# A change to a kernel

A Trainium2 kernel in raw Bass. Each change is traced through the code before it is run; then its result is given, and at the end why.

## The inputs

From the reference program:

~~~python
D_MODEL = 2048
BATCH = 1
SEQ = 256
DEPTH = 2
MIX_WIDTH = D_MODEL
RET_WIDTH = D_MODEL // 4
RET_HEAD_DIM = 128
RET_HEADS = RET_WIDTH // RET_HEAD_DIM
RET_CHUNK = 128
RWKV_WIDTH = D_MODEL // 4
RWKV_HEAD_DIM = 64
RWKV_HEADS = RWKV_WIDTH // RWKV_HEAD_DIM
RWKV_DECAY_RANK = max(32, int(round(1.8 * D_MODEL ** 0.5 / 32)) * 32)
RWKV_A_RANK = max(32, int(round(1.8 * D_MODEL ** 0.5 / 32)) * 32)
RWKV_V_RANK = max(32, int(round(1.3 * D_MODEL ** 0.5 / 32)) * 32)
RWKV_GATE_RANK = max(32, int(round(0.6 * D_MODEL ** 0.8 / 32)) * 32)
RWKV_GN_EPS = 64e-5
NSA_WIDTH = MIX_WIDTH - RET_WIDTH - RWKV_WIDTH
NSA_HEAD_DIM = 64
NSA_HEADS = NSA_WIDTH // NSA_HEAD_DIM
NSA_KV_GROUPS = 4
NSA_KV_WIDTH = NSA_KV_GROUPS * NSA_HEAD_DIM
CMP_BLOCK = 32
CMP_STRIDE = 16
CMP_HIDDEN = 4 * NSA_HEAD_DIM
SLC_BLOCK = 64
SLC_TOPK = 16
WINDOW = 512
Q_BLOCK = 128
ROPE_THETA = 10000.0
MLP_HIDDEN = 4 * D_MODEL
RMS_EPS = 1e-6
NEG_INF = -1e30
FORCED_SCORE = 1e9
~~~

The reference program's inputs, by name, type and shape:

~~~text
x: float32 [1, 256, 2048]
ln1_g: float32 [2, 2048]
w_in: float32 [2, 2048, 6640]
w_in_vres: float32 [1, 2048, 64]
rwkv_mix: float32 [2, 1984]
rwkv_vres_mix: float32 [1, 64]
rwkv_w0: float32 [2, 512]
rwkv_w2: float32 [2, 96, 512]
rwkv_a0: float32 [2, 512]
rwkv_a2: float32 [2, 96, 512]
rwkv_v0: float32 [1, 512]
rwkv_v2: float32 [1, 64, 512]
rwkv_g2: float32 [2, 256, 512]
rwkv_k_k: float32 [2, 512]
rwkv_k_a: float32 [2, 512]
rwkv_r_k: float32 [2, 8, 64]
rwkv_ln_g: float32 [2, 512]
rwkv_ln_b: float32 [2, 512]
nsa_q_norm: float32 [2, 64]
nsa_k_norm: float32 [2, 3, 64]
nsa_cmp_pe: float32 [2, 2, 32, 64]
nsa_cmp_k_w1: float32 [2, 2048, 256]
nsa_cmp_k_w2: float32 [2, 256, 64]
nsa_cmp_v_w1: float32 [2, 2048, 256]
nsa_cmp_v_w2: float32 [2, 256, 64]
w_out: float32 [2, 2048, 2048]
ln2_g: float32 [2, 2048]
w_up: float32 [2, 2048, 8192]
w_down: float32 [2, 8192, 2048]
~~~

## The kernel

This version passes the check below. Parts that the changes do not touch are left out, as marked.

~~~python
import concourse.bass as bass
from concourse import mybir
from contextlib import ExitStack
D, T, DEPTH = 2048, 256, 2
KT = D // 128
N_IN, N_CMP, N_OUT, N_GRP = 53, 4, 16, 4
LAYER_SLABS = N_IN + N_CMP + N_OUT + N_GRP * 32
SLABS = DEPTH * LAYER_SLABS
RING = 4
HALF = KT // 2
RW_R, RW_K, RW_V, RW_W, RW_A, RW_G, RW_X = 0, 4, 8, 12, 13, 14, 16
RT_Q, RT_K, RT_V, RT_G = 17, 21, 25, 29
NS_Q, NS_KS, NS_KW, NS_KC, NS_VC, NS_VS, NS_VW = 33, 41, 43, 45, 47, 49, 51
# ... lines 14 to 16 left out
for _n, _w in [("g1", 16), ("g2", 16), ("mix", 17), ("w0", 4), ("a0", 4), ("v0", 4), ("kk", 4), ("ka", 4), ("rk", 4),
               ("lng", 4), ("lnb", 4), ("kn_c", 1), ("ng", 6), ("pe_k", 16), ("pe_v", 16)]:
# ... lines 19 to 23 left out
for _n, _w in [("ident", 128), ("one_d", 128), ("blk_mean", 128), ("blk_sum", 128), ("one_h", 128), ("rot_r", 128),
               ("rot_n", 128), ("cos_r", 256), ("sin_r", 256), ("cos_n", 256), ("sin_n", 256), ("cos_c", 16), ("sin_c", 16),
               ("decay", 1024), ("causal", 256), ("cmp_add", 32), ("cmp_vis", 32), ("rw_mask", 256), ("lev", 768),
# ... lines 27 to 31 left out
NLW = 2560
# ... lines 33 to 35 left out
def hybrid_trunk(nc, slabs, x_in, vecs, consts, small, cmpw, out, v_first, dbg=None):
    f32, f32r = mybir.dt.float32, mybir.dt.float32r
    ACT, ALU, AX = mybir.ActivationFunctionType, mybir.AluOpType, mybir.AxisListType
    ctx = ExitStack()
    with ctx:
# ... lines 41 to 49 left out
        PB = base[0]
        BLK_t = nc.alloc_sbuf_tensor_at("cmp_blocks", [128, 2 * 16 * 120], f32r, offset=PB)
        P_t = place("proj", N_IN * T)
        F1_t = place("act_f1", KT * 2 * T, f32r, PB)
        U_t = place("act_up", KT * 2 * T, f32r, PB + 32768)
        LW_t = place("lowrank_w", NLW, at=PB + N_IN * T * 4)
        base[0] = PB + 65536
        raw_t = place("raw", RING * KT * 128)
        RBB = base[0]
        hi_t = place("w_hi", 4 * HALF * 128, f32r)
        lo_t = place("w_lo", 4 * HALF * 128, f32r)
        RB = nc.alloc_sbuf_tensor_at("scratch_b", [128, 8192], f32, offset=RBB)
        bc_t = place("bcopy", 2 * T)
# ... lines 63 to 73 left out
        ST_t = place("state", 256)
# ... lines 75 to 79 left out
        P = P_t[:, :].rearrange("p (k t) -> p k t", t=T)
        def con(name):
            return CM_t[:, CON[name][0]:CON[name][1]]
        def vec(l, name, i=0):
            c = l * NVEC + VEC[name][0] + i
            return VV_t[:, c:c + 1]
        def eps(i):
            return EPS_t[:, i:i + 1]
        E_RMS, E_KK, E_GN, E_LN8 = 0, 1, 2, 3
        PS_t = ctx.enter_context(nc.psum_tensor("banks", [128, 8, 512], f32))
        HID = P_t[:, NS_KC * T:(NS_KC + 4) * T]
        HT = HID[:, 512:1024]
        GL = SN_t[:, 0:96]
        SQ = P_t[:, RT_Q * T:RT_Q * T + 4 * T]
# ... lines 94 to 102 stand in the diff
            return RB[:, 512 * (u % 3):512 * (u % 3) + 512]
        UN = [(qt, tt, br) for qt in range(8) for tt in range(2) for br in range(2)]
        def bankc(j, w):
            return PS_t[:, j, 0:w]
        sems = {}
        def sem(name):
            if name not in sems:
# ... lines 110 to 118 left out
        stat_mm, stat_ln, rstd_ready = sem("stat_mm"), sem("stat_ln"), sem("rstd_ready")
        out_done, const_ready = sem("out_done"), sem("const_ready")
        dchain, achain = sem("dve_chain"), sem("act_chain")
        PER = dict(ks_ready=2, blk_sum=4, blk_hi=2, blk_lo=2, hid_ready=1, gelu_e=1, hv_ready=1, cmp_mm=1,
                   kc_sq=1, kc_ready=1, kc_mm=1, kc_rstd=1, kc_done=1,
                   nz=1, n_sq=3, n_mm=3, n_rstd=3, n_g=3, n_cos=3, n_sum=3, n_ln=3, n_rope=3, nv_t=1, nv_ev=1, ng_t=1, ng_e=1, ng_done=1,
                   cs_mm=2, cs_ready=2, cs_max=2, cs_exp=2, cs_p=2, cs_t=2, cs_ev=2,
# ... lines 126 to 133 stand in the diff
            return ins.then_inc(sem(name), 1)
        def need(eng, name, l, k=None):
            eng.wait_ge(sem(name), (PER[name] if k is None else k) + l * PER[name])
        def J_in(l): return l * LAYER_SLABS
        def J_qk(l): return J_in(l) + 4
        def J_cmp(l): return J_qk(l) + 12
        def J_rw(l): return J_cmp(l) + N_CMP
# ... lines 141 to 161 left out
        def _(sp):
# ... lines 163 to 165 left out
            def load(s, i):
                dst = raw_t[:, (s % RING) * KT * 128:(s % RING + 1) * KT * 128]
                src = slabs[s, :, :] if isinstance(i, int) else slabs[bass.ds(i * 4 + s, 1), :, :].rearrange("a p n -> (a p) n")
                sp.dma_start(dst, src).then_inc(raw_in[s % RING], 16)
# ... lines 170 to 186 left out
        def _(pool):
            def square(k, n, i, first):
# ... lines 189 to 193 left out
                else:
                    pool.tensor_tensor(acc_t[:, :], acc_t[:, :], psq_t[:, :], ALU.add).then_inc(pool_acc, 1)
# ... lines 196 to 208 left out
        def _(act):
            acount = [0]
            def link(ins):
                acount[0] += 1
                ins.then_inc(achain, 1)
                act.wait_ge(achain, acount[0])
            def split_hi(s, i):
                act.wait_ge(raw_in[s % RING], i * 16 + 16 * (s // RING + 1))
                for a in range(2):
# ... lines 218 to 220 left out
                    act.activation(hi_t[:, (h % 4) * 1024:(h % 4) * 1024 + 1024],
                                   raw_t[:, (s % RING) * 2048 + a * 1024:(s % RING) * 2048 + a * 1024 + 1024],
                                   ACT.Copy).then_inc(hi_ready, 1)
            def phase(J0, count, evac_hi, w=T, ahead=0, peel=1, aux=None):
                def body(n, s, i):
# ... lines 226 to 230 left out
                    act.activation(bc_t[:, (s % 2) * T:(s % 2) * T + w], PS_t[:, s % RING, w:2 * w], ACT.Copy).then_inc(bc_ready, 1)
# ... lines 232 to 238 left out
            def x_hi_step(nm, l, gname, dst):
                def f(n, i):
                    act.wait_ge(xg_ready, i * 4 + (16 * (nm - 1) + n + 1))
                    act.activation(dyn(dst, n * 512, 2048, i, 256), t_t[:, :], ACT.Copy).then_inc(x_hi, 1)
                return f
            def u_hi_step(l, g):
                def f(n, i):
                    act.wait_ge(up_sq, i * 4 + (64 * l + 16 * g + n + 1))
                    act.activation(dyn(U_t, n * 512, 2048, i, 256), sq_t[:, :], ACT.Copy).then_inc(u_hi, 1)
# ... lines 248 to 299 left out
            def nsa(l):
                act.wait_ge(half_done, 2 * J_out(l))
                up(act.activation(RG, P_t[:, RT_G * T:(RT_G + 4) * T], ACT.Exp, scale=-1.0), "r_gate")
                need(act, "nv_t", l)
                for tt in range(2):
                    ins = act.activation(P_t[:, NS_VS * T + 512 * tt:NS_VS * T + 512 * tt + 512], bankc(2 + tt, 512), ACT.Copy)
# ... lines 306 to 310 left out
                for b in range(2):
                    ins = act.activation(RSQ[:, 512 * b:512 * b + 512], bankc(4 + b, 512), ACT.Square)
                up(ins, "r_sq")
                for tt in range(2):
                    need(act, "cs_t", l, tt + 1)
                    up(act.activation(PC[:, 256 * tt:256 * tt + 256], PS_t[:, 6 + tt, 0:256], ACT.Copy), "cs_ev")
                need(act, "r_mm", l)
                for b in range(2):
                    ins = act.activation(RSQ[:, 512 * b:512 * b + 512], bankc(2 + b, 512), ACT.Ln, bias=eps(E_RMS))
                link(ins)
                up(act.activation(RSQ, RSQ, ACT.Exp, scale=-0.5), "r_rstd")
                def exps(u):
                    tt, w = UN[u][1], 128 * (UN[u][1] + 1)
                    need(act, "s_max", l, u + 1)
                    S = SB(u)
                    mx = MX[:, 8 * (u % 4):8 * (u % 4) + 8]
                    for h in range(2):
                        ins = act.activation(S[:, h * w:(h + 1) * w], S[:, h * w:(h + 1) * w], ACT.Exp, bias=mx[:, h:h + 1],
                                             accum_out=mx[:, 2 + h:3 + h])
                    up(ins, "s_exp")
                def evac(u):
# ... lines 332 to 336 left out
                    up(act.activation(PTB[:, 512 * (u % 2):512 * (u % 2) + n], PS_t[:, 2 + u % 2, 0:n], ACT.Copy), "p_ev")
                def ohi(v):
                    qt, tt = v // 2, v % 2
                    need(act, "o_mm", l, v + 1)
                    up(act.activation(F0_t[:, (M_NS + qt) * 512 + tt * 128:(M_NS + qt) * 512 + tt * 128 + 128],
                                      PS_t[:, 4 + v % 2, 0:128], ACT.Copy), "o_hi")
                for u in range(32 + 2):
                    if u < 32:
                        exps(u)
                    if u == 1:
                        need(act, "r_fin", l)
                        F = F0_t[:, M_RT * 512:(M_RT + 4) * 512].rearrange("p (k c) -> p k c", c=512)
                        up(act.activation(F[:, :, 0:256], RO.rearrange("p (k t) -> p k t", t=256), ACT.Copy), "r_hi")
# ... lines 350 to 353 left out
            def rwkv(l):
                need(act, "w_mix", l)
                if l == 0:
                    act.dma_start(v_first, P_t[:, RW_V * T:(RW_V + 4) * T]).then_inc(sem("vf_out"), 16)
                else:
                    act.dma_start(VF_t, v_first).then_inc(sem("vf_in"), 16)
                up(act.activation(P[:, RW_W, :], P[:, RW_W, :], ACT.Tanh), "w_tw")
                up(act.activation(P_t[:, RW_G * T:(RW_G + 2) * T], P_t[:, RW_G * T:(RW_G + 2) * T], ACT.Sigmoid), "w_xg")
                need(act, "w_lr", l)
                for b, (dst, bias) in enumerate([(0, "w0"), (1024, "a0"), (2048, "v0")][:3 if l else 2]):
                    for c in range(4):
                        ins = act.activation(RB[:, dst + 256 * c:dst + 256 * c + 256], PS_t[:, 2 * b + c // 2, (c % 2) * 256:(c % 2) * 256 + 256],
                                             ACT.Sigmoid, bias=vec(l, bias, c))
                up(ins, "w_e")
                for b in range(2):
                    ins = act.activation(PD[:, 512 * b:512 * b + 512], bankc(6 + b, 512), ACT.Copy)
                up(ins, "w_g")
                need(act, "w_scan", l)
                act.activation(PD[:, 3072:4096], PD[:, 2048:3072], ACT.Exp, scale=-KAPPA)
                act.activation(PD[:, 4096:5120], PD[:, 2048:3072], ACT.Exp, scale=KAPPA)
                up(act.activation(PD[:, 5120:6144], RB[:, 0:1024], ACT.Exp, scale=-KAPPA), "w_pow")
                need(act, "w_kk", l)
                up(act.activation(RB[:, 4096:5120], RB[:, 3072:4096], ACT.Square), "w_kk2")
                need(act, "w_kmax", l)
                link(act.activation(RB[:, 4096:5120], RB[:, 4096:5120], ACT.Ln, scale=65536.0))
# ... lines 379 to 403 stand in the diff
                    link(act.activation(RB[:, 7184:7192], RB[:, 7176:7184], ACT.Ln, scale=1.0 / 64, bias=eps(E_GN)))
                    up(act.activation(RB[:, 7184:7192], RB[:, 7184:7192], ACT.Exp, scale=-0.5), "w_yrs")
                    need(act, "w_yb", l, tt + 1)
                    F = F0_t[:, M_RW * 512:(M_RW + 4) * 512].rearrange("p (k c) -> p k c", c=512)
                    up(act.activation(F[:, :, tt * 128:tt * 128 + 128], RB[:, 6144:6656].rearrange("p (k t) -> p k t", t=128), ACT.Copy), "w_hi")
            act.wait_ge(vec_in, 16)
            act.wait_ge(x_in_s, 64)
            for n in range(KT):
                act.activation(F0_t[:, n * 512:n * 512 + 256], X_t[:, n * T:(n + 1) * T], ACT.Copy, scale=vec(0, "g1", n)).then_inc(x_hi, 1)
# ... lines 413 to 415 left out
            for l in range(DEPTH):
                if l:
                    act.wait_ge(half_done, 2 * J_in(l))
                act.dma_start(LW_t[:, :], small[l, :, :]).then_inc(sem("small_in"), 16)
# ... lines 420 to 441 left out
        def _(dve):
            dcount = [0]
            def link(ins):
                dcount[0] += 1
                ins.then_inc(dchain, 1)
                dve.wait_ge(dchain, dcount[0])
            def split_lo(s, i, a):
# ... lines 449 to 451 left out
                dve.tensor_tensor(lo_t[:, c:c + 1024], raw_t[:, (s % RING) * 2048 + a * 1024:(s % RING) * 2048 + a * 1024 + 1024],
                                  hi_t[:, c:c + 1024].bitcast(f32), ALU.subtract).then_inc(lo_ready, 1)
            def dyn(t, c, k, i, w):
                return t[:, c:c + w] if isinstance(i, int) else t[:, bass.ds(i * k + c, w)]
            def phase(J0, count, evac, w=T, ahead=0, peel=1, aux=None):
                def body(n, s, i):
# ... lines 458 to 463 left out
                    dve.tensor_tensor(s_t[:, 0:w], PS_t[:, s % RING, 0:w], bc_t[:, (s % 2) * T:(s % 2) * T + w], ALU.add).then_inc(sum_ready, 1)
# ... lines 465 to 471 left out
            def proj_evac(tile):
                def f(n, i):
                    dve.tensor_tensor(dyn(P_t, (tile + n) * T, 4 * T, i, T), s_t[:, :], rstd_t[:, :], ALU.mult).then_inc(evac_done, 1)
# ... lines 475 to 479 left out
            def up_evac(l, g):
                def f(n, i):
# ... lines 482 to 486 left out
                    dve.tensor_tensor(dyn(U_t, n * 512 + 256, 2048, i, 256), sq_t[:, :], dyn(U_t, n * 512, 2048, i, 256).bitcast(f32),
                                      ALU.subtract).then_inc(evac_done, 1)
                return f
            def x_evac(nm, l, gname, dst, norm):
                def f(n, i):
# ... lines 492 to 494 left out
                    if norm:
# ... lines 496 to 499 left out
                        dve.tensor_tensor(dyn(dst, n * 512 + 256, 2048, i, 256), t_t[:, :], dyn(dst, n * 512, 2048, i, 256).bitcast(f32),
                                          ALU.subtract).then_inc(evac_done, 1)
                return f
            def blocks(l):
                def aux(n, i):
# ... lines 505 to 507 left out
                    if n == 0:
                        for g in range(4):
                            r = slice(64 * (g % 2), 64 * (g % 2) + 64)
                            src = cols(P_t[r, :], i, (NS_KC + g // 2) * T, 2 * T, T)
# ... lines 512 to 554 left out
            def gelu(l):
                H = HID[:, 0:240]
                def aux(n, i):
# ... lines 558 to 567 left out
                    if n == 3:
                        for ht in range(2):
                            for pg in range(2):
                                src = HID[:, 256 + 120 + 60 * ht + 30 * pg:256 + 120 + 60 * ht + 30 * pg + 30].rearrange("p (h n) -> p h n", n=15)
# ... lines 572 to 639 left out
            def nsa(l):
# ... lines 641 to 676 left out
                def maxes(u):
# ... lines 678 to 682 left out
                    S = SB(u)
# ... lines 684 to 690 left out
                def probs(u):
# ... lines 692 to 694 left out
                    S = SB(u)
# ... lines 696 to 698 left out
                    for h in range(2):
                        ins = dve.tensor_scalar(S[:, h * w:(h + 1) * w], S[:, h * w:(h + 1) * w], mx[:, 6 + h:7 + h], None, ALU.mult)
                    up(ins, "s_p")
                def olo(v):
# ... lines 703 to 705 left out
                    up(dve.tensor_tensor(F0_t[:, c + 256:c + 384], PS_t[:, 4 + v % 2, 0:128], F0_t[:, c:c + 128].bitcast(f32), ALU.subtract), "o_lo")
                need(dve, "r_gate", l)
                link(dve.tensor_scalar(RG, RG, 1.0, None, ALU.add))
                link(dve.reciprocal(RG, RG))
                link(dve.tensor_tensor(RG, RG, P_t[:, RT_G * T:(RT_G + 4) * T], ALU.mult))
                need(dve, "r_sq", l)
                for b in range(2):
                    ins = dve.tensor_tensor(RO[:, 512 * b:512 * b + 512], bankc(4 + b, 512), RG[:, 512 * b:512 * b + 512], ALU.mult)
# ... lines 714 to 718 left out
                for u in range(32 + 3):
                    if u == 3:
                        need(dve, "r_hi", l)
                        F = F0_t[:, M_RT * 512:(M_RT + 4) * 512].rearrange("p (k c) -> p k c", c=512)
                        up(dve.tensor_tensor(F[:, :, 256:512], RO.rearrange("p (k t) -> p k t", t=256), F[:, :, 0:256].bitcast(f32),
                                             ALU.subtract), "r_lo")
# ... lines 725 to 730 left out
            def rwkv(l):
                need(dve, "o_lo", l)
                for c in range(4):
                    ins = dve.tensor_scalar(RB[:, 3072 + 256 * c:3328 + 256 * c], P[:, RW_K + c, :], vec(l, "kk", c), None, ALU.mult)
                up(ins, "w_kk")
                need(dve, "w_e", l)
                for c in range(4):
                    ins = dve.tensor_tensor_scan(PD[:, 2048 + 256 * c:2304 + 256 * c], con("scan"), RB[:, 256 * c:256 * c + 256], 0.0, ALU.mult, ALU.add)
                link(ins)
                up(dve.tensor_tensor(RB[:, 0:1024], PD[:, 2048:3072], RB[:, 0:1024], ALU.subtract), "w_scan")
                V, K, R_ = P_t[:, RW_V * T:(RW_V + 4) * T], P_t[:, RW_K * T:(RW_K + 4) * T], P_t[:, RW_R * T:(RW_R + 4) * T]
                if l:
                    dve.wait_ge(sem("vf_in"), 16)
                    link(dve.tensor_tensor(PD[:, 6144:7168], VF_t, V, ALU.subtract))
                    link(dve.tensor_tensor(PD[:, 6144:7168], PD[:, 6144:7168], RB[:, 2048:3072], ALU.mult))
                    link(dve.tensor_tensor(V, V, PD[:, 6144:7168], ALU.add))
                for c in range(4):
                    ins = dve.tensor_scalar(PD[:, 6144 + 256 * c:6400 + 256 * c], RB[:, 1024 + 256 * c:1280 + 256 * c], 1.0, vec(l, "ka", c), ALU.subtract, ALU.mult)
                link(ins)
                link(dve.scalar_tensor_tensor(out=K, in0=PD[:, 6144:7168], scalar=1.0, in1=K, op0=ALU.add, op1=ALU.mult))
                for c in range(4):
                    ins = dve.scalar_tensor_tensor(out=PD[:, 6144 + 256 * c:6400 + 256 * c], in0=P[:, RW_R + c, :], scalar=vec(l, "rk", c), in1=P[:, RW_K + c, :],
                                                   op0=ALU.mult, op1=ALU.mult)
                up(ins, "w_rk")
                need(dve, "w_kkmm", l)
                for b in range(2):
                    ins = dve.tensor_scalar(RB[:, 4096 + 512 * b:4608 + 512 * b], bankc(b, 512), 1e-24, None, ALU.max)
                up(ins, "w_kmax")
                need(dve, "w_pow", l)
                need(dve, "w_kmax", l)
                dve.tensor_copy(WC_t[:, :].rearrange("p (c k) -> p c k", k=4),
                                PD[:, 3072:4096].rearrange("p (c k t) -> p c k t", k=4, t=64)[:, :, :, 63])
                link(dve.tensor_tensor(R_, R_, PD[:, 3072:4096], ALU.mult))
                link(dve.tensor_tensor(K, K, PD[:, 4096:5120], ALU.mult))
                need(dve, "w_krs", l)
                link(dve.tensor_tensor(RB[:, 3072:4096], RB[:, 3072:4096], RB[:, 4096:5120], ALU.mult))
                link(dve.tensor_tensor(RB[:, 1024:2048], RB[:, 1024:2048], RB[:, 3072:4096], ALU.mult))
                dve.tensor_tensor(RB[:, 1024:2048], RB[:, 1024:2048], PD[:, 4096:5120], ALU.mult)
                link(dve.scalar_tensor_tensor(out=RB[:, 3072:4096], in0=RB[:, 3072:4096], scalar=-1.0, in1=PD[:, 5120:6144], op0=ALU.mult, op1=ALU.mult))
                need(dve, "w_bmm", l)
                for b in range(2):
                    ins = dve.tensor_tensor(PD[:, 1024 + 512 * b:1536 + 512 * b], bankc(2 + b, 512), V[:, 512 * b:512 * b + 512], ALU.mult)
# ... lines 773 to 826 stand in the diff
                        link(dve.tensor_tensor(SN_t[:, :], PS_t[:, 2, 0:256], ST_t[:, :], ALU.add))
# ... lines 828 to 846 stand in the diff
                    link(dve.tensor_tensor(YO, YO, PD[:, 1024:2048].rearrange("p (c t) -> p c t", t=T)[:, :, tsl], ALU.add))
                    up(dve.tensor_tensor(YO, YO, PD[:, 0:1024].rearrange("p (c t) -> p c t", t=T)[:, :, tsl], ALU.mult), "w_yb")
                    need(dve, "w_hi", l, tt + 1)
                    F = F0_t[:, M_RW * 512:(M_RW + 4) * 512].rearrange("p (k c) -> p k c", c=512)
                    up(dve.tensor_tensor(F[:, :, 256 + tt * 128:384 + tt * 128], YO, F[:, :, tt * 128:tt * 128 + 128].bitcast(f32), ALU.subtract), "w_lo")
                need(dve, "w_lo", l)
            dve.memset(EPS_t[:, E_RMS:E_RMS + 1], 1e-6)
# ... lines 854 to 859 left out
            for n in range(KT):
                dve.wait_ge(x_hi, n + 1)
                dve.scalar_tensor_tensor(out=F0_t[:, n * 512 + 256:n * 512 + 512], in0=X_t[:, n * T:(n + 1) * T], scalar=vec(0, "g1", n),
                                         in1=F0_t[:, n * 512:n * 512 + 256].bitcast(f32), op0=ALU.mult, op1=ALU.subtract).then_inc(x_lo, 1)
                if n % 4 == 3:
                    split_lo(n // 8, 0, n // 4 % 2)
            for l in range(DEPTH):
# ... lines 867 to 871 left out
                phase(J_rw(l), 13, proj_evac(RW_R), aux=norms(l))
                phase(J_rw(l) + 13, 4, proj_evac(RW_R + 13), peel=0, aux=gelu(l))
# ... lines 874 to 888 left out
        def _(pe):
# ... lines 890 to 917 left out
            def stats(nm):
                def f():
                    pe.wait_ge(pool_acc, 16 * (nm + 1))
                    pe.matmul(PS_t[:, 4, 0:T], con("one_d"), acc_t[:, :], start=True, stop=True).then_inc(stat_mm, 1)
                return f
            def mm(o, a, b, start=True, stop=True):
                return pe.matmul(o, a, b, start=start, stop=stop, skip_group_check=True)
# ... lines 925 to 974 left out
            def nsa(l):
# ... lines 976 to 1007 left out
                def scores(u):
# ... lines 1009 to 1012 left out
                    for h in range(2):
                        r = slice(64 * h, 64 * h + 64)
                        ins = mm(PS_t[:, u % 2 + 6 * h, 0:w], P[r, NS_Q + qt, 128 * tt:128 * tt + 128],
                                 P[r, NS_KS + 2 * br + qt // 4, 0:w])
                    up(ins, "s_mm")
                def transposes(u):
# ... lines 1019 to 1025 left out
                    S = SB(u)
                    for j in range(2 * (tt + 1)):
                        ins = pe.transpose(PS_t[:, 2 + u % 2, 128 * j:128 * j + 128], S[:, 128 * j:128 * j + 128], con("ident"))
                    up(ins, "p_t")
                def values(u):
# ... lines 1031 to 1034 left out
                    if u % 2 == 0:
# ... lines 1036 to 1040 left out
                        mm(O, RA[:, 512 + 512 * (qt // 4) + 128 * (qt % 4):640 + 512 * (qt // 4) + 128 * (qt % 4)],
                           PC[:, 256 * tt + 128 * (qt // 4):256 * tt + 128 * (qt // 4) + 128], start=True, stop=False)
                    for h in range(2):
                        g = 2 * (qt // 4) + h
                        for kt in range(tt + 1):
                            V = P_t[:, NS_VS * T + 512 * kt + 256 * br + 64 * g:NS_VS * T + 512 * kt + 256 * br + 64 * g + 64]
                            ins = mm(O[64 * h:64 * h + 64, :], V, PTB[:, 512 * (u % 2) + 128 * (h * (tt + 1) + kt):512 * (u % 2) + 128 * (h * (tt + 1) + kt) + 128],
# ... lines 1048 to 1061 left out
            def rwkv(l):
# ... lines 1063 to 1065 left out
                w2, a2, v2 = (LW_t[:, LW[n][0]:LW[n][1]] for n in ("w2", "a2", "v2"))
                for b, (w, src) in enumerate([(w2, RW_W), (a2, RW_A), (v2, RW_X)][:3 if l else 2]):
                    for c in range(4):
                        mm(PS_t[:, 2 * b + c // 2, (c % 2) * 256:(c % 2) * 256 + 256], w[:, 128 * c:128 * c + 128], P[:, src, :], start=c % 2 == 0)
                need(pe, "w_xg", l)
                for c in range(4):
                    for k in range(2):
                        g2 = LW_t[:, LW["g2"][0] + 512 * k + 128 * c:LW["g2"][0] + 512 * k + 128 * c + 128]
                        ins = mm(PS_t[:, 6 + c // 2, (c % 2) * 256:(c % 2) * 256 + 256], g2, P[:, RW_G + k, :], start=c % 2 == 0 and k == 0, stop=k == 1)
# ... lines 1075 to 1077 left out
                for b in range(2):
                    ins = mm(bankc(b, 512), con("blk_sum"), RB[:, 4096 + 512 * b:4608 + 512 * b])
                up(ins, "w_kkmm")
                need(pe, "w_rk", l)
                for b in range(2):
                    ins = mm(bankc(2 + b, 512), con("blk_sum"), PD[:, 6144 + 512 * b:6656 + 512 * b])
                up(ins, "w_bmm")
# ... lines 1085 to 1168 stand in the diff
                            mm(o, BT[r, hs], TA[r, 512 + 64 * h:576 + 64 * h], start=h < 2, stop=False)
# ... lines 1170 to 1180 stand in the diff
                def F0(k):
                    return F0_t[:, 512 * k:512 * k + 512]
                phase(J_in(l), 4, F0, x_lo if l == 0 else evac_done, J_down(l - 1, N_GRP - 1) if l else 0, after_first=stats(2 * l))
                phase(J_qk(l), 12, F0, None, 0)
                for kv in range(2):
                    def blk(k, kv=kv):
                        return BLK_t[:, 1920 * kv + 120 * k:1920 * kv + 120 * k + 120]
# ... lines 1188 to 1204 left out
def _constants():
# ... lines 1206 to 1208 left out
    c["ident"] = np.eye(128)
# ... lines 1210 to 1237 left out
    c["rw_mask"] = np.concatenate([same & (p[:, None] < p[None, :]), same & (p[:, None] <= p[None, :])], 1).astype(float)
    c["lev"] = np.concatenate([((p[None, :] >> s) % 2 == 1) & ((p[:, None] >> s) == (p[None, :] >> s) - 1) for s in range(6)], 1).astype(float)
# ... lines 1240 to 1310 left out
~~~

## The check

Each version is built for the chip and then run in the instruction-level simulator with its race detector on. The run must end, and the outputs must be finite and agree with the reference within bounds. A version can fail by a data race, a semaphore race, a deadlock, NaN or inf, wrong values, a read of memory that it has not written, or a refusal by the build. The simulator fills memory that was never written with NaN and refuses most reads of bytes that still belong to an earlier tile.

## Change 1, to the kernel above

~~~diff
--- before.py
+++ after.py
@@ -94,9 +94,14 @@
         DIF = P_t[:, NS_VS * T:NS_VS * T + 4 * T]
         PD = P_t[:, RT_Q * T:]
         VF_t = PD[:, 7168:8192]
-        BD, TA, TB, PP, NM = RB[:, 4096:6144], RB[:, 0:1024], RB[:, 2048:3072], RB[:, 6144:7168], RB[:, 7168:8192]
-        LBK = PD[:, 2048:6144]
-        LB, LK = LBK[:, 0:2048], LBK[:, 2048:4096]
+        TAs, TBs = [RB[:, 0:1024], RB[:, 4096:5120]], [RB[:, 2048:3072], RB[:, 5120:6144]]
+        PPs, NMs = [RB[:, 6144:7168], PD[:, 6144:7168]], [RB[:, 7168:8192], PD[:, 7168:8192]]
+        BKT = [P_t[:, RW_V * T:(RW_V + 4) * T], PD[:, 6144:7168]]
+        LBs = [PD[:, 2048:4096], LW_t[:, 0:2048]]
+        LKq = [[PD[:, 4096 + 512 * q:4608 + 512 * q] for q in range(4)],
+               [LW_t[:, 2048:2560], PD[:, 8192:8704], PD[:, 8704:9216], bc_t[:, :]]]
+        def lbank(g, x, h):
+            return 4 * (g % 2) + 2 * x + h
         PTB, CS, PC, MX, C1 = RB[:, 1536:2560], RB[:, 2560:3072], RB[:, 3072:3584], RB[:, 3584:3616], RB[:, 3616:3664]
         INN, RSQ, RO, RG = RB[:, 4096:5632], RB[:, 4096:5120], RB[:, 5632:6656], RB[:, 6656:7680]
         def SB(u):
@@ -126,8 +131,8 @@
                    s_mm=32, s_max=32, s_exp=32, s_p=32, p_t=32, p_ev=32, o_half=16, o_mm=16, o_hi=16, o_lo=16,
                    r_rot=2, r_cos=2, r_rope=2, r_vt=1, r_vev=1, r_in=4, r_dec=4, r_o=1, r_sq=1, r_mm=1, r_rstd=1, r_gate=1, r_out=1, r_fin=1, vc_out=1, r_hi=1, r_lo=1,
                    w_dif=5, w_mix=5, w_tw=1, w_sgx=1, w_xg=1, w_lr=1, w_e=1, w_sig=1, w_g=1, w_scan=1, w_pow=1, w_kk=1, w_kk2=1, w_kkmm=1,
-                   w_kmax=1, w_krs=1, w_rk=1, w_bmm=1, w_bv=1, w_til=1, w_vt=1, w_vev=1, w_bz=1, w_bkt=2, w_bkev=2, w_bd=2,
-                   w_l=4, w_lm=4, w_nm=24, w_am=4, w_ae=4, w_pm=20, w_pe=20, w_bm=20, w_be=20, w_xz=2,
+                   w_kmax=1, w_krs=1, w_rk=1, w_bmm=1, w_bv=1, w_til=1, w_vt=1, w_vev=1, w_bkt=2, w_bkev=2,
+                   w_l=4, w_lm=4, w_nm=24, w_am=4, w_ae=4, w_pm=20, w_pe=20, w_bm=20, w_be=20, w_xz=1,
                    w_x=4, w_xe=4, w_u=4, w_ue=4, w_s=4, w_se=4, w_y=2, w_ysum=2, w_ysq=2, w_yvar=2, w_yrs=2, w_yn=2, w_yt=2, w_yb=2, w_hi=2, w_lo=2)
         def up(ins, name):
             assert name in PER
@@ -379,25 +384,29 @@
                 up(act.activation(RB[:, 4096:5120], RB[:, 4096:5120], ACT.Exp, scale=-0.5, bias=eps(E_KK)), "w_krs")
                 need(act, "w_vt", l)
                 for tt in range(2):
-                    ins = act.activation(P_t[:, RW_W * T + 512 * tt:RW_W * T + 512 * tt + 512], bankc(tt, 512), ACT.Copy)
+                    ins = act.activation(P_t[:, RW_W * T + 512 * tt:RW_W * T + 512 * tt + 512], bankc(4 + tt, 512), ACT.Copy)
                 up(ins, "w_vev")
                 act.wait_ge(sem("vf_out"), 16)
+                for s in range(1, 6):
+                    for st in range(4):
+                        tt, q = st // 2, st % 2
+                        need(act, "w_pm", l, 4 * (s - 1) + st + 1)
+                        up(act.activation(PPs[tt][:, 512 * q:512 * q + 512], bankc(st, 512), ACT.Copy), "w_pe")
                 for tt in range(2):
                     need(act, "w_bkt", l, tt + 1)
                     for q in range(2):
-                        ins = act.activation(P_t[:, RW_V * T + 512 * q:RW_V * T + 512 * q + 512], bankc(2 + q, 512), ACT.Copy)
+                        ins = act.activation(BKT[tt][:, 512 * q:512 * q + 512], bankc(5 + q, 512), ACT.Copy)
                     up(ins, "w_bkev")
-                    for s in range(1, 6):
-                        for q in range(2):
-                            need(act, "w_pm", l, 10 * tt + 2 * (s - 1) + q + 1)
-                            up(act.activation(RB[:, 6144 + 512 * q:6656 + 512 * q], bankc(q, 512), ACT.Copy), "w_pe")
+                    if tt == 0:
+                        need(act, "w_xz", l)
                     for c in range(2):
                         r = slice(64 * c, 64 * c + 64)
                         ch = 2 * tt + c
                         need(act, "w_x", l, ch + 1)
-                        up(act.activation(RB[r, 0:512], PS_t[r, 0, :], ACT.Copy), "w_xe")
+                        up(act.activation(TAs[tt][r, 0:512].rearrange("p (c h i) -> p h c i", h=2, i=64),
+                                          PS_t[r, 0:2, 0:256].rearrange("p h (c i) -> p h c i", i=64), ACT.Copy), "w_xe")
                         need(act, "w_u", l, ch + 1)
-                        up(act.activation(RB[r, 512:1024], PS_t[r, 1, :], ACT.Copy), "w_ue")
+                        up(act.activation(TAs[tt][r, 512:1024], PS_t[r, 0, :], ACT.Copy), "w_ue")
                     need(act, "w_ysum", l, tt + 1)
                     up(act.activation(RB[:, 6656:7168], RB[:, 6144:6656], ACT.Square), "w_ysq")
                     need(act, "w_yvar", l, tt + 1)
@@ -773,54 +782,54 @@
                 up(ins, "w_bv")
                 up(dve.memset(ST_t[:, :], 0.0), "w_til")
                 need(dve, "w_til", l)
-                up(dve.memset(BD, 0.0), "w_bz")
-                need(dve, "w_bz", l)
-                BD5 = BD.rearrange("p (c h a t) -> p c h a t", c=4, h=2, a=2)
+                m = con("rw_mask").unsqueeze(1).to_broadcast([128, 2, 256])
+                for g in range(4):
+                    tt, cp = g // 2, g % 2
+                    need(dve, "w_l", l, g + 1)
+                    for x in range(2):
+                        for h in range(2):
+                            src = bankc(lbank(g, x, h), 512).rearrange("p (c w) -> p c w", w=256)
+                            if x == 0:
+                                dst = LBs[tt][:, 1024 * cp:1024 * cp + 1024].rearrange("p (c h w) -> p c h w", h=2, w=256)[:, :, h, :]
+                                dve.tensor_tensor(dst, src, m, ALU.mult)
+                            else:
+                                for c in range(2):
+                                    ins = dve.tensor_tensor(LKq[tt][2 * cp + c][:, 256 * h:256 * h + 256], src[:, c, :], con("rw_mask"), ALU.mult)
+                    up(ins, "w_lm")
+                need(dve, "w_lm", l)
+                def level_mask(s, st):
+                    tt, q = st // 2, st % 2
+                    mk = con("lev")[:, 128 * s:128 * s + 128].unsqueeze(1).to_broadcast([128, 4, 128])
+                    LB4 = LBs[tt].rearrange("p (h a t) -> p h a t", a=2, t=128)
+                    up(dve.tensor_tensor(NMs[tt][:, 512 * q:512 * q + 512].rearrange("p (h t) -> p h t", t=128), LB4[:, 4 * q:4 * q + 4, 0, :], mk, ALU.mult), "w_nm")
+                def four(t, q):
+                    return t[:, 512 * q:512 * q + 512].rearrange("p (h t) -> p h t", t=128)
+                idb = con("ident").unsqueeze(1).to_broadcast([128, 4, 128])
+                for st in range(4):
+                    level_mask(0, st)
+                for st in range(4):
+                    tt, q = st // 2, st % 2
+                    need(dve, "w_am", l, st + 1)
+                    dve.tensor_tensor(four(TAs[tt], q), bankc(st, 512).rearrange("p (h t) -> p h t", t=128), idb, ALU.add)
+                    up(dve.tensor_tensor(four(TBs[tt], q), four(NMs[tt], q), idb, ALU.add), "w_ae")
+                    need(dve, "w_ae", l, st + 1)
+                    level_mask(1, st)
+                for s in range(1, 6):
+                    for st in range(4):
+                        tt, q = st // 2, st % 2
+                        if s < 5:
+                            need(dve, "w_pm", l, 4 * (s - 1) + st + 1)
+                            level_mask(s + 1, st)
+                        need(dve, "w_bm", l, 4 * (s - 1) + st + 1)
+                        if s > 1:
+                            need(dve, "w_be", l, 4 * (s - 2) + st + 1)
+                        if s < 5:
+                            dve.tensor_tensor(TAs[tt][:, 512 * q:512 * q + 512], TAs[tt][:, 512 * q:512 * q + 512], bankc(st, 512), ALU.add)
+                        up(dve.tensor_tensor(TBs[tt][:, 512 * q:512 * q + 512], TBs[tt][:, 512 * q:512 * q + 512], bankc(4 + st, 512), ALU.add), "w_be")
+                need(dve, "w_be", l)
+                dve.memset(TAs[0], 0.0)
+                up(dve.memset(TAs[1], 0.0), "w_xz")
                 for tt in range(2):
-                    if tt:
-                        need(dve, "w_y", l, tt)
-                    for h in range(2):
-                        r = slice(64 * h, 64 * h + 64)
-                        for a, src in enumerate([RB[r, 3072:4096], P_t[r, RW_R * T:(RW_R + 4) * T]]):
-                            s3 = src.rearrange("p (c t) -> p c t", t=T)[:, :, tt * 128:tt * 128 + 128]
-                            ins = dve.tensor_copy(BD5[r, :, h, a, :], s3)
-                    up(ins, "w_bd")
-                    m = con("rw_mask").unsqueeze(1).to_broadcast([128, 2, 256])
-                    for q in range(4):
-                        need(dve, "w_l", l, 2 * tt + q // 2 + 1)
-                        for x, L in enumerate([LB, LK]):
-                            b = 2 * (q % 2) + x
-                            ins = dve.tensor_tensor(L[:, 512 * q:512 * q + 512].rearrange("p (h w) -> p h w", w=256),
-                                                    bankc((4 if q // 2 else 0) + b, 512).rearrange("p (h w) -> p h w", w=256), m, ALU.mult)
-                        if q % 2:
-                            up(ins, "w_lm")
-                    need(dve, "w_lm", l, 2 * tt + 2)
-                    LB4 = LB.rearrange("p (h a t) -> p h a t", a=2, t=128)
-                    def level_mask(s, q):
-                        mk = con("lev")[:, 128 * s:128 * s + 128].unsqueeze(1).to_broadcast([128, 4, 128])
-                        up(dve.tensor_tensor(NM[:, 512 * q:512 * q + 512].rearrange("p (h t) -> p h t", t=128), LB4[:, 4 * q:4 * q + 4, 0, :], mk, ALU.mult), "w_nm")
-                    idb = con("ident").unsqueeze(1).to_broadcast([128, 4, 128])
-                    for q in range(2):
-                        level_mask(0, q)
-                    for q in range(2):
-                        need(dve, "w_am", l, 2 * tt + q + 1)
-                        dve.tensor_tensor(TA[:, 512 * q:512 * q + 512].rearrange("p (h t) -> p h t", t=128), bankc(q, 512).rearrange("p (h t) -> p h t", t=128), idb, ALU.add)
-                        up(dve.tensor_tensor(TB[:, 512 * q:512 * q + 512].rearrange("p (h t) -> p h t", t=128), NM[:, 512 * q:512 * q + 512].rearrange("p (h t) -> p h t", t=128), idb, ALU.add), "w_ae")
-                    for s in range(1, 6):
-                        for q in range(2):
-                            need(dve, "w_ae", l, 2 * tt + q + 1)
-                            if s > 1:
-                                need(dve, "w_pm", l, 10 * tt + 2 * (s - 2) + q + 1)
-                                need(dve, "w_be", l, 10 * tt + 2 * (s - 2) + q + 1)
-                            level_mask(s, q)
-                        for q in range(2):
-                            k = 10 * tt + 2 * (s - 1) + q + 1
-                            need(dve, "w_bm", l, k)
-                            if s < 5:
-                                dve.tensor_tensor(TA[:, 512 * q:512 * q + 512], TA[:, 512 * q:512 * q + 512], bankc(2 + q, 512), ALU.add)
-                            up(dve.tensor_tensor(TB[:, 512 * q:512 * q + 512], TB[:, 512 * q:512 * q + 512], bankc(4 + q, 512), ALU.add), "w_be")
-                    need(dve, "w_be", l, 10 * tt + 10)
-                    up(dve.memset(TA, 0.0), "w_xz")
                     for c in range(2):
                         ch = 2 * tt + c
                         need(dve, "w_s", l, ch + 1)
@@ -828,19 +837,22 @@
                         up(dve.tensor_tensor(ST_t[:, :].rearrange("p (c i) -> p c i", i=64), SN_t[:, :].rearrange("p (c i) -> p c i", i=64),
                                              WC_t[:, :].rearrange("p (c k) -> p c k", k=4)[:, :, ch:ch + 1].to_broadcast([128, 4, 64]), ALU.mult), "w_se")
                     need(dve, "w_y", l, tt + 1)
-                    Y3 = PS_t[:, 3, :].rearrange("p (h i) -> p h i", i=64)
+                    Y4 = PS_t[:, 3:5, 0:256].rearrange("p h (c i) -> p c h i", i=64)
                     YC = RB[:, 6144:6656]
                     YC3 = YC.rearrange("p (h i) -> p h i", i=64)
-                    link(dve.tensor_reduce(RB[:, 7168:7176], Y3, AX.X, ALU.add))
+                    link(dve.tensor_reduce(RB[:, 7168:7176].rearrange("p (c h) -> p c h", h=2), Y4, AX.X, ALU.add))
                     link(dve.tensor_scalar(RB[:, 7168:7176], RB[:, 7168:7176], 1.0 / 64, None, ALU.mult))
-                    up(dve.tensor_tensor(YC3, Y3, RB[:, 7168:7176].unsqueeze(2).to_broadcast([128, 8, 64]), ALU.subtract), "w_ysum")
+                    for h in range(2):
+                        ins = dve.tensor_tensor(YC.rearrange("p (c h i) -> p c h i", h=2, i=64)[:, :, h, :], Y4[:, :, h, :],
+                                                RB[:, 7168:7176].rearrange("p (c h) -> p c h", h=2)[:, :, h:h + 1].to_broadcast([128, 4, 64]), ALU.subtract)
+                    up(ins, "w_ysum")
                     need(dve, "w_ysq", l, tt + 1)
                     up(dve.tensor_reduce(RB[:, 7176:7184], RB[:, 6656:7168].rearrange("p (h i) -> p h i", i=64), AX.X, ALU.add), "w_yvar")
                     need(dve, "w_yrs", l, tt + 1)
                     up(dve.tensor_tensor(RB[:, 6656:7168].rearrange("p (h i) -> p h i", i=64), YC3, RB[:, 7184:7192].unsqueeze(2).to_broadcast([128, 8, 64]), ALU.mult), "w_yn")
                     need(dve, "w_yt", l, tt + 1)
                     for c in range(4):
-                        ins = dve.tensor_scalar(RB[:, 6144 + 128 * c:6272 + 128 * c], PS_t[:, 4, 128 * c:128 * c + 128], vec(l, "lng", c), vec(l, "lnb", c), ALU.mult, ALU.add)
+                        ins = dve.tensor_scalar(RB[:, 6144 + 128 * c:6272 + 128 * c], PS_t[:, 7, 128 * c:128 * c + 128], vec(l, "lng", c), vec(l, "lnb", c), ALU.mult, ALU.add)
                     link(ins)
                     YO = RB[:, 6144:6656].rearrange("p (c t) -> p c t", t=128)
                     tsl = slice(tt * 128, tt * 128 + 128)
@@ -1085,84 +1097,96 @@
                 need(pe, "w_til", l)
                 for tt in range(2):
                     for c in range(4):
-                        ins = pe.transpose(PS_t[:, tt, 128 * c:128 * c + 128], P[:, RW_V + c, 128 * tt:128 * tt + 128], con("ident"))
+                        ins = pe.transpose(PS_t[:, 4 + tt, 128 * c:128 * c + 128], P[:, RW_V + c, 128 * tt:128 * tt + 128], con("ident"))
                 up(ins, "w_vt")
                 VT = P_t[:, RW_W * T:RW_W * T + 1024]
-                BT = P_t[:, RW_V * T:RW_V * T + 512]
-                KTt = P_t[:, RW_V * T + 512:RW_V * T + 1024]
+                AT, BTl = RB[:, 3072:4096], RB[:, 1024:2048]
+                RT_, KT_ = P_t[:, RW_R * T:(RW_R + 4) * T], P_t[:, RW_K * T:(RW_K + 4) * T]
+                for g in range(4):
+                    tt, cp = g // 2, g % 2
+                    if g == 1:
+                        need(pe, "w_vev", l)
+                    if g >= 2:
+                        need(pe, "w_lm", l, g - 1)
+                    for c in range(2 * cp, 2 * cp + 2):
+                        o = slice(256 * c + 128 * tt, 256 * c + 128 * tt + 128)
+                        for x, L in enumerate([BTl, KT_]):
+                            for a, M in enumerate([AT, RT_]):
+                                for h in range(2):
+                                    r = slice(64 * h, 64 * h + 64)
+                                    w = 256 * (c % 2) + 128 * a
+                                    ins = mm(PS_t[:, lbank(g, x, h), w:w + 128], L[r, o], M[r, o], start=w == 0)
+                    up(ins, "w_l")
+                need(pe, "w_lm", l)
+                for st in range(4):
+                    need(pe, "w_nm", l, st + 1)
+                    for h in range(4):
+                        o = 512 * (st % 2) + 128 * h
+                        ins = mm(PS_t[:, st, 128 * h:128 * h + 128], NMs[st // 2][:, o:o + 128], con("ident"), start=h == 0)
+                    up(ins, "w_am")
+                for s in range(1, 6):
+                    for st in range(4):
+                        tt, q = st // 2, st % 2
+                        need(pe, "w_nm", l, 4 * s + st + 1)
+                        if s == 1:
+                            need(pe, "w_ae", l, st + 1)
+                        else:
+                            need(pe, "w_be", l, 4 * (s - 2) + st + 1)
+                        for h in range(4):
+                            o = 512 * q + 128 * h
+                            ins = mm(PS_t[:, st, 128 * h:128 * h + 128], NMs[tt][:, o:o + 128], TAs[tt][:, o:o + 128], start=h == 0)
+                        up(ins, "w_pm")
+                    for st in range(4):
+                        tt, q = st // 2, st % 2
+                        need(pe, "w_pe", l, 4 * (s - 1) + st + 1)
+                        for h in range(4):
+                            o = slice(512 * q + 128 * h, 512 * q + 128 * h + 128)
+                            if s < 5:
+                                mm(PS_t[:, st, 128 * h:128 * h + 128], TBs[tt][:, o], PPs[tt][:, o], start=h == 0)
+                            ins = mm(PS_t[:, 4 + st, 128 * h:128 * h + 128], PPs[tt][:, o], TBs[tt][:, o], start=h == 0)
+                        up(ins, "w_bm")
                 for tt in range(2):
-                    ts_ = slice(128 * tt, 128 * tt + 128)
-                    need(pe, "w_vev", l)
-                    if tt:
-                        need(pe, "w_se", l, 2 * tt)
-                        need(pe, "w_ysum", l, tt)
-                    for c in range(4):
-                        pe.transpose(PS_t[:, 2, 128 * c:128 * c + 128], RB[:, 1024 + 256 * c + 128 * tt:1152 + 256 * c + 128 * tt], con("ident"))
-                        ins = pe.transpose(PS_t[:, 3, 128 * c:128 * c + 128], P[:, RW_K + c, ts_], con("ident"))
-                    up(ins, "w_bkt")
-                    need(pe, "w_bd", l, tt + 1)
-                    need(pe, "w_bkev", l, tt + 1)
                     if tt:
                         need(pe, "w_yb", l, tt)
+                    else:
+                        need(pe, "w_be", l)
+                    need(pe, "w_vev", l)
                     for c in range(4):
-                        rhs = BD[:, 512 * c:512 * c + 512]
-                        b0 = (4 if c // 2 else 0) + 2 * (c % 2)
-                        mm(bankc(b0, 512), RB[:, 1024 + 256 * c + 128 * tt:1152 + 256 * c + 128 * tt], rhs)
-                        ins = mm(bankc(b0 + 1, 512), P[:, RW_K + c, ts_], rhs)
-                        if c % 2:
-                            up(ins, "w_l")
-                    need(pe, "w_lm", l, 2 * tt + 2)
-                    for q in range(2):
-                        need(pe, "w_nm", l, 12 * tt + q + 1)
-                        for h in range(4):
-                            o = 512 * q + 128 * h
-                            ins = mm(PS_t[:, q, 128 * h:128 * h + 128], NM[:, o:o + 128], con("ident"), start=h == 0)
-                        up(ins, "w_am")
-                    for s in range(1, 6):
-                        for q in range(2):
-                            need(pe, "w_nm", l, 12 * tt + 2 * s + q + 1)
-                            if s == 1:
-                                need(pe, "w_ae", l, 2 * tt + q + 1)
-                            else:
-                                need(pe, "w_be", l, 10 * tt + 2 * (s - 2) + q + 1)
-                            for h in range(4):
-                                o = 512 * q + 128 * h
-                                ins = mm(PS_t[:, q, 128 * h:128 * h + 128], NM[:, o:o + 128], TA[:, o:o + 128], start=h == 0)
-                            up(ins, "w_pm")
-                        for q in range(2):
-                            k = 10 * tt + 2 * (s - 1) + q + 1
-                            need(pe, "w_pe", l, k)
-                            for h in range(4):
-                                o = 512 * q + 128 * h
-                                if s < 5:
-                                    mm(PS_t[:, 2 + q, 128 * h:128 * h + 128], TB[:, o:o + 128], PP[:, o:o + 128], start=h == 0)
-                                ins = mm(PS_t[:, 4 + q, 128 * h:128 * h + 128], PP[:, o:o + 128], TB[:, o:o + 128], start=h == 0)
-                            up(ins, "w_bm")
-                    need(pe, "w_xz", l, tt + 1)
-                    BD5 = BD.rearrange("p (c h a t) -> p c h a t", c=4, h=2, a=2)
-                    LB4 = LB.rearrange("p (h a t) -> p h a t", a=2, t=128)
-                    LK4 = LK.rearrange("p (h a t) -> p h a t", a=2, t=128)
-                    Y = PS_t[:, 3, :]
+                        pe.transpose(PS_t[:, 5, 128 * c:128 * c + 128], BTl[:, 256 * c + 128 * tt:256 * c + 128 * tt + 128], con("ident"))
+                        ins = pe.transpose(PS_t[:, 6, 128 * c:128 * c + 128], KT_[:, 256 * c + 128 * tt:256 * c + 128 * tt + 128], con("ident"))
+                    up(ins, "w_bkt")
+                    need(pe, "w_xz", l)
+                    BT, KTt = BKT[tt][:, 0:512], BKT[tt][:, 512:1024]
+                    LB4 = LBs[tt].rearrange("p (h a t) -> p h a t", a=2, t=128)
+                    TA, TB = TAs[tt], TBs[tt]
+                    def LK(h, a, r=slice(0, 128)):
+                        return LKq[tt][h // 2].rearrange("p (h a t) -> p h a t", h=2, a=2)[:, h % 2, a, r]
+                    def Y(h, r=slice(0, 128)):
+                        return PS_t[r, 3 + h % 2, 64 * (h // 2):64 * (h // 2) + 64]
                     for h in range(8):
-                        mm(Y[:, 64 * h:64 * h + 64], LK4[:, h, 1, :], VT[:, 512 * tt + 64 * h:512 * tt + 64 * h + 64], start=h == 0, stop=False)
+                        mm(Y(h), LK(h, 1), VT[:, 512 * tt + 64 * h:512 * tt + 64 * h + 64], start=h < 2, stop=False)
                     for c in range(2):
                         ch = 2 * tt + c
                         r = slice(64 * c, 64 * c + 64)
                         if ch:
                             need(pe, "w_se", l, ch)
                         for h in range(8):
-                            o = slice(64 * h, 64 * h + 64)
-                            S = ST_t[:, 64 * (h // 2):64 * (h // 2) + 64]
-                            mm(PS_t[r, 0, o], BD5[:, h // 2, h % 2, 0, r], S, start=h == 0, stop=False)
-                            ins = mm(PS_t[r, 0, o], LK4[:, h, 0, r], VT[:, 512 * tt + 64 * h:512 * tt + 64 * h + 64], start=False)
+                            hr = slice(64 * (h % 2), 64 * (h % 2) + 64)
+                            t_ = slice(256 * (h // 2) + 64 * ch, 256 * (h // 2) + 64 * ch + 64)
+                            X = PS_t[r, h % 2, 64 * (h // 2):64 * (h // 2) + 64]
+                            mm(X, AT[hr, t_], ST_t[hr, 64 * (h // 2):64 * (h // 2) + 64], start=h < 2, stop=False)
+                            ins = mm(X, LK(h, 0, r), VT[:, 512 * tt + 64 * h:512 * tt + 64 * h + 64], start=False)
                         up(ins, "w_x")
                         for h in range(8):
-                            mm(Y[r, 64 * h:64 * h + 64], BD5[:, h // 2, h % 2, 1, r], ST_t[:, 64 * (h // 2):64 * (h // 2) + 64], start=False, stop=False)
+                            hr = slice(64 * (h % 2), 64 * (h % 2) + 64)
+                            t_ = slice(256 * (h // 2) + 64 * ch, 256 * (h // 2) + 64 * ch + 64)
+                            mm(Y(h, r), RT_[hr, t_], ST_t[hr, 64 * (h // 2):64 * (h // 2) + 64], start=False, stop=False)
                         need(pe, "w_xe", l, ch + 1)
                         for h in range(8):
-                            ins = mm(PS_t[r, 1, 64 * h:64 * h + 64], TB[:, 128 * h + 64 * c:128 * h + 64 * c + 64], TA[:, 64 * h:64 * h + 64], start=h == 0)
+                            ins = mm(PS_t[r, 0, 64 * h:64 * h + 64], TB[:, 128 * h + 64 * c:128 * h + 64 * c + 64], TA[:, 64 * h:64 * h + 64], start=h == 0)
                         up(ins, "w_u")
                         need(pe, "w_ue", l, ch + 1)
+                        need(pe, "w_bkev", l, tt + 1)
                         for h in range(8):
                             o = PS_t[64 * (h % 2):64 * (h % 2) + 64, 2, 64 * (h // 2):64 * (h // 2) + 64]
                             hs = slice(64 * h, 64 * h + 64)
@@ -1170,11 +1194,11 @@
                             ins = mm(o, KTt[r, hs], VT[r, 512 * tt + 64 * h:512 * tt + 64 * h + 64], start=False)
                         up(ins, "w_s")
                     for h in range(8):
-                        ins = mm(Y[:, 64 * h:64 * h + 64], LB4[:, h, 1, :], TA[:, 512 + 64 * h:576 + 64 * h], start=False)
+                        ins = mm(Y(h), LB4[:, h, 1, :], TA[:, 512 + 64 * h:576 + 64 * h], start=False)
                     up(ins, "w_y")
                     need(pe, "w_yn", l, tt + 1)
                     for c in range(4):
-                        ins = pe.transpose(PS_t[:, 4, 128 * c:128 * c + 128], RB[:, 6656 + 128 * c:6784 + 128 * c], con("ident"))
+                        ins = pe.transpose(PS_t[:, 7, 128 * c:128 * c + 128], RB[:, 6656 + 128 * c:6784 + 128 * c], con("ident"))
                     up(ins, "w_yt")
             pe.wait_ge(con_in, 16)
             for l in range(DEPTH):
~~~

### Trace

1. Hunks in order.
 - Names: TA/TB/PP/NM become per-`tt` pairs in RB and PD. BKT[1] is PD[6144:7168]. LBs[1] is LW_t[0:2048]. LKq[1] is LW_t[2048:2560], PD[8192:9216] and bc_t. BD is gone.
 - PER: `w_bz` and `w_bd` removed, `w_xz` goes 2 to 1.
 - ACT: VT copied from banks 4,5; 20 PP copies moved ahead of the `tt` loop; BKT from banks 5,6; `w_xe` reads banks 0,1; `w_ue` reads bank 0.
 - DVE: masks for all four g, inversion over four st, memset of both TAs, Y from banks 3,4, yt from bank 7.
 - PE: 64-row score matmuls, four-way inversion, new tail banks.

2. Bounds. P_t has 53·256 = 13568 columns. PD starts at 17·256 = 4352, so it has 9216 columns and PD[8704:9216] ends exactly at the end. LW_t has 2560 columns, all used. bc_t has 2·256 = 512. RB runs to 8192. No allocation grows.

3. Do the new homes still hold live data?
 - LW_t: PE last reads it in the `w_lr`/`g2` matmuls. DVE first writes LBs[1] after `need(dve, "w_l", l, g + 1)` with g=2, an increment later on PE, where matmuls complete in program order. The next `small_in` DMA waits on `half_done` of later PE work.
 - bc_t: its earlier reader is DVE's own `sum_ready` add, and ACT's writes precede that add through `bc_ready`. A later ACT write follows later projection matmuls.
 - PD[7168:8192] is VF_t. In layer 1 DVE waits `vf_in` and reads it under `link` before writing NMs[1].
 - PD[8192:9216] held DIF and the NSA values. The mix precedes `w_mix`, and `need(dve, "o_lo", l)` follows the last value matmuls. The mix code itself is left out.

4. TAs[1]/TBs[1] are RB[4096:6144]. The krs values there are read by a linked DVE multiply before `w_til`. AT at RB[3072:4096] and BTl at RB[1024:2048] overlap none of TA, TB, PP or NM, so they survive to tt=1. The tail scratch RB[6144:7192] overlaps only PPs[0] and NMs[0], dead by then.

5. Score banks. `lbank(g,x,h)` gives banks 0–3 for even g and 4–7 for odd g. Could the g=0 write meet unread data? Banks 0,1 were read for `w_kmax` and banks 2,3 for `w_bv`, both before `w_til`. VT sits in banks 4,5, and g=1 waits `w_vev`. Banks 6,7 were copied by ACT for `w_g`, earlier on the same FIFO. For g=2 the wait is w_lm ≥ 1, for g=3 it is 2.

6. Row tiles. h=0 and h=1 use rows 0–63 and 64–127, which can run together; the Trainium skill's PSUM page says different row tiles must not write one bank at once. Here x,h select the bank, so they differ. Bank (x,0) gets w=0 with start, then 128, 256, 384 without; the first clears the bank's bits and the rest overwrite. Each column range has a single matmul, so the values are right.

7. Layout. Mask x=0 writes column 1024cp + 512c + 256h, which is 256·head. x=1 writes LKq[2cp+c] at 256h, and `LK(h,a)` reads LKq[h//2] at h%2. These agree. The broadcast `m` and the slices have shape [128,2,256]; the x=1 slices are [128,256].

8. Inversion counts.
 - Level 0 masks give w_nm 1–4, level 1 gives 5–8, and level s+1 in trip s gives up to 24. PE waits 4s+st+1: s=1, st=0 waits 5; s=5, st=3 waits 24.
 - w_pm, w_pe, w_bm and w_be index 4(s-1)+st+1, ending at 20, matching PER.
 - s=1, st=0: `w_ae` 1 frees bank 0; pm writes it; ACT copies and raises w_pe 1; bm then writes banks 0 and 4. DVE needs pm 1 before replacing NM, then bm 1 before updating TA and TB.
 - s=3: PE waits w_be 4+st+1 before refilling bank st, so the previous TA read is finished. Bank 4+st is covered by the same wait.
 - s=5: bm omits bank st and DVE omits TA; both tests are `s < 5`.

9. Circular wait? DVE for st waits bm(st); PE issues all four pm before bm, and those pm need only the previous trip's masks and w_be. DVE produces both in st order without waiting on the next pm. ACT needs pm only, so the cycle does not exist.

10. Same-engine reads in DVE. TB reads NMs after w_am, which implies w_nm. TA/TB updates wait w_ae through PE, or w_be explicitly for s>1. ACT's PP overwrite at s+1 follows a pm issued after the old bm reads.

11. Memset. `need(dve, "w_be", l)` precedes zeroing both TAs; the last pm read them before bm 20. ACT waits `w_xz` once at tt=0, enough for both, since the increment is on the second memset of a FIFO engine.

12. Tail, tt=0. PE waits w_be 20, so banks 4–7 are free, and ACT's w_pe frees banks 0–3. Transposes fill banks 5,6. BKT[0] overwrites V after `vf_out`, and V's PE and DVE reads finished before. KT_ and BTl remain.

13. X. Even heads write bank 0, odd heads bank 1, columns 64·(h//2). `start=h < 2` is once per bank per half. The first matmul has K=64, and its lhsT and rhs share `hr`; ST's layout (partition 64·(h%2), column 64·(h//2)) matches the S output. The `w_xe` destination is 64·(2c+h), source columns 0–255 of both banks, all written. U then takes bank 0 after `w_xe`.

14. Y. `start=h < 2` opens banks 3 and 4; later additions use start=False on set bits. The RT_ row tiles again split by h parity into different banks. Is BT ready for S? `need(pe, "w_bkev", l, tt + 1)` stands before it. ST waits: ch 1–3 need w_se 1–3; ch 0 uses the `w_til` memset.

15. Tail, tt=1. The old ysum wait is gone, but `need(pe, "w_yb", l, tt)` is later than ysum and yt, so banks 3, 4 and 7 are drained. BKT[1] overwrites PPs[1], last read by bm 20. LBs[1] and LKq[1] have not been rewritten. ACT reaches w_bkt 2 after `w_hi`, and PE needs no tt=1 ACT result before issuing it, so it proceeds.

16. Legality. Y4 and the `w_xe` source are PSUM reads spanning two banks, which the Trainium skill's advanced page allows on TRN2. Each keeps dim 0 as partitions with three free dims. Each DVE operation has at most one PSUM input. Y4 reduces i into (c h), and the two subtract slices match.

17. Weighing: no printed line yields a fault. The riskiest new access is DVE writing LBs[1] over the low-rank weights, closed by the `w_l` wait; next are the 64-row matmuls, closed by the parity banks. A left-out user of bc_t or DIF is the remaining doubt. The forecast is that the version should pass.

Verdict before the run: it passes the check (chance of passing: 84 in 100).

### Result

The version passed the check.

## Why change 1 passed

A near version failed with a data race:

~~~text
PsumBankConflict: PSUM bank conflict (core 0): Activation READ(banks) and the earlier PE WRITE(banks) both use PSUM bank 0, partitions 0-31, and nothing orders them: the earlier instruction is PE instruction #2214 and engine Activation is only synchronized with PE instructions through #2205.
Prior Instruction I-13183 :  PE Matmult out=[dt.float32@banks_set+256:[[4096, 128], [1, 128]]] in=[dt.float32@scratch_b_60_set+3328:[[8192, 64], [1, 128]], dt.float32@scratch_b_60_set+1280:[[8192, 64], [1, 128]]] start_tensor_calc=False stop_tensor_calc=True tile_size=(64, 128) tile_position=(0, 0) 
[cut]
~~~

From that version to this one:

~~~diff
--- before.py
+++ after.py
@@ -133,5 +133,5 @@
                    w_dif=5, w_mix=5, w_tw=1, w_sgx=1, w_xg=1, w_lr=1, w_e=1, w_sig=1, w_g=1, w_scan=1, w_pow=1, w_kk=1, w_kk2=1, w_kkmm=1,
                    w_kmax=1, w_krs=1, w_rk=1, w_bmm=1, w_bv=1, w_til=1, w_vt=1, w_vev=1, w_bkt=2, w_bkev=2,
-                   w_l=4, w_lm=4, w_nm=24, w_am=4, w_ae=4, w_pm=20, w_pe=20, w_bm=20, w_be=20, w_xz=2,
+                   w_l=4, w_lm=4, w_nm=24, w_am=4, w_ae=4, w_pm=20, w_pe=20, w_bm=20, w_be=20, w_xz=1,
                    w_x=4, w_xe=4, w_u=4, w_ue=4, w_s=4, w_se=4, w_y=2, w_ysum=2, w_ysq=2, w_yvar=2, w_yrs=2, w_yn=2, w_yt=2, w_yb=2, w_hi=2, w_lo=2)
         def up(ins, name):
@@ -385,5 +385,5 @@
                 need(act, "w_vt", l)
                 for tt in range(2):
-                    ins = act.activation(P_t[:, RW_W * T + 512 * tt:RW_W * T + 512 * tt + 512], bankc(tt, 512), ACT.Copy)
+                    ins = act.activation(P_t[:, RW_W * T + 512 * tt:RW_W * T + 512 * tt + 512], bankc(4 + tt, 512), ACT.Copy)
                 up(ins, "w_vev")
                 act.wait_ge(sem("vf_out"), 16)
@@ -1098,5 +1098,5 @@
                 for tt in range(2):
                     for c in range(4):
-                        ins = pe.transpose(PS_t[:, tt, 128 * c:128 * c + 128], P[:, RW_V + c, 128 * tt:128 * tt + 128], con("ident"))
+                        ins = pe.transpose(PS_t[:, 4 + tt, 128 * c:128 * c + 128], P[:, RW_V + c, 128 * tt:128 * tt + 128], con("ident"))
                 up(ins, "w_vt")
                 VT = P_t[:, RW_W * T:RW_W * T + 1024]
~~~

In the passing version the V transposes write `PS_t[:, 4 + tt, ...]`, ACT copies them out with `bankc(4 + tt, 512)`, and PE's group g=0 scores write only banks 0–3. The first scores into banks 4–7 are g=1, behind `if g == 1: need(pe, "w_vev", l)`. The order therefore holds although g=0 does not wait for the copy. The change from `w_xz=2` to `w_xz=1` is a separate repair that the message does not report: DVE raises `w_xz` once per layer, so a wait for 2 in layer 0 could never be met.

The near version put both transposes and copies in banks 0 and 1. ACT waited only for `w_vt`, and g=0 rewrote those banks with no `w_vev` wait. The message shows this. Operand offset 1280 is `BTl` at c=1, tt=0 (1024+256); 3328 is `AT` at c=1 (3072+256); output offset 256 is `w`; tile position (0, 0) is h=0. That is the ninth g=0 matmul, after eight for c=0. PE #2205 plus nine is #2214, so #2205 is the transpose that raises `w_vt`. The ACT instruction is not named, but between ACT's wait for `w_vt` and its next wait on PE, for `w_pm`, its only read of bank 0 is the V copy at tt=0.

The deciding rule is the message's: two engines on one bank and partitions need an order. The Trainium skill's PSUM page states it for bank and quadrant, as a hardware error on the chip. The near version was not run on a chip.

The trace in hindsight. Step 5 decided it: "VT sits in banks 4,5, and g=1 waits `w_vev`" is the protection that the near version lacked, though step 17 ranked `LBs[1]` as riskier.

Step 9 is false where it says the pm "need only the previous trip's masks and w_be": at s=1 they wait for `w_ae`, and the masks come from before the trips. The absence of a cycle still follows.

Step 3 rested on left-out lines for the mix, as it said. The pass settles the step 17 doubt about bc_t and DIF for the simulated run only.

To carry over. When the wait for a copy out of PSUM moves later, past new matmul groups, check that each bank the copy reads is first rewritten only behind that wait; a wait at a later group protects only against the writes issued from that group on.
